# Reordered Vector-engine work in the closing RMSNorm: last residual sums, token statistics and scaled outputs of the two token halves

A Trainium2 kernel in raw Bass, reviewed for correctness before it was run.

## The reference

~~~python
import math
import jax, jax.numpy as jnp
from jax import lax
import numpy as np
D_MODEL = 1024
BATCH = 1
SEQ = 1024
DEPTH = 1
GLA_HEADS = 4
GLA_DK = 64
GLA_DV = 128
GLA_QK_WIDTH = GLA_HEADS * GLA_DK
GLA_WIDTH = GLA_HEADS * GLA_DV
GATE_RANK = 16
GATE_NORMALIZER = 16.0
CHUNK = 64
CONV_WIDTH = D_MODEL // 2
CONV_GROUPS = 8
CONV_K = 3
MIX_WIDTH = GLA_WIDTH + CONV_WIDTH
D_FF = int(math.ceil(8 * D_MODEL / 3 / 256) * 256)
NORM_EPS = 1e-6
COL_Q = GLA_QK_WIDTH
COL_K = GLA_QK_WIDTH
COL_V = GLA_WIDTH
COL_G = GLA_WIDTH
COL_A = GATE_RANK
COL_CB = CONV_WIDTH
COL_CC = CONV_WIDTH
COL_CH = CONV_WIDTH
IN_COLS = COL_Q + COL_K + COL_V + COL_G + COL_A + COL_CB + COL_CC + COL_CH
def rmsnorm(x, g):
    xf = x.astype(jnp.float32)
    y = xf * lax.rsqrt(jnp.mean(xf * xf, axis=-1, keepdims=True) + NORM_EPS)
    return (y * g.astype(jnp.float32)).astype(x.dtype)
def gla_chunked(q, k, v, log_a):
    bsz, seq, heads, dk = q.shape
    dv = v.shape[-1]
    n_chunks = seq // CHUNK
    def to_chunks(t):
        return t.astype(jnp.float32).reshape(bsz, n_chunks, CHUNK, heads, t.shape[-1]).transpose(1, 0, 3, 2, 4)
    q, k, v, log_a = to_chunks(q), to_chunks(k), to_chunks(v), to_chunks(log_a)
    b = jnp.cumsum(log_a, axis=-2)
    b_last = b[..., -1:, :]
    q_i = q * jnp.exp(b)
    k_i = k * jnp.exp(-b)
    k_s = k * jnp.exp(b_last - b)
    causal = jnp.tril(jnp.ones((CHUNK, CHUNK), dtype=bool))
    scores = jnp.einsum('nbhck,nbhsk->nbhcs', q_i, k_i)
    scores = jnp.where(causal, scores, 0.0)
    o_intra = jnp.einsum('nbhcs,nbhsv->nbhcv', scores, v)
    chunk_kv = jnp.einsum('nbhsk,nbhsv->nbhkv', k_s, v)
    chunk_decay = jnp.exp(b_last[..., 0, :])
    def step(state, inp):
        dec, kv_c = inp
        return dec[..., None] * state + kv_c, state
    state0 = jnp.zeros((bsz, heads, dk, dv), jnp.float32)
    _, state_prev = lax.scan(step, state0, (chunk_decay, chunk_kv))
    o_inter = jnp.einsum('nbhck,nbhkv->nbhcv', q_i, state_prev)
    o = o_intra + o_inter
    return o.transpose(1, 0, 3, 2, 4).reshape(bsz, seq, heads, dv)
def causal_depthwise_conv(u, w):
    seq = u.shape[1]
    u_pad = jnp.pad(u, ((0, 0), (CONV_K - 1, 0), (0, 0)))
    y = w[0] * u_pad[:, 0:seq]
    for j in range(1, CONV_K):
        y = y + w[j] * u_pad[:, j:j + seq]
    return y
def first_inputs(seed: int = 0) -> dict:
    key = jax.random.key(seed)
    ks = jax.random.split(key, 16)
    f32 = jnp.float32
    n = lambda k, shape, scale: (jax.random.normal(k, shape, f32) * scale)
    return {
        "x": n(ks[0], (BATCH, SEQ, D_MODEL), 1.0),
        "norm1_g": 1.0 + n(ks[1], (DEPTH, D_MODEL), 0.02),
        "w_in": n(ks[2], (DEPTH, D_MODEL, IN_COLS), D_MODEL ** -0.5),
        "w_gate_up": n(ks[3], (DEPTH, GATE_RANK, GLA_QK_WIDTH), GATE_RANK ** -0.5),
        "b_gate": n(ks[4], (DEPTH, GLA_QK_WIDTH), 0.01),
        "gla_norm_g": 1.0 + n(ks[5], (DEPTH, GLA_DV), 0.02),
        "conv_w": n(ks[6], (DEPTH, CONV_K, CONV_WIDTH), CONV_K ** -0.5),
        "w_out": n(ks[7], (DEPTH, MIX_WIDTH, D_MODEL), MIX_WIDTH ** -0.5),
        "norm2_g": 1.0 + n(ks[8], (DEPTH, D_MODEL), 0.02),
        "w_ffn_gate": n(ks[9], (DEPTH, D_MODEL, D_FF), D_MODEL ** -0.5),
        "w_ffn_up": n(ks[10], (DEPTH, D_MODEL, D_FF), D_MODEL ** -0.5),
        "w_ffn_down": n(ks[11], (DEPTH, D_FF, D_MODEL), D_FF ** -0.5),
        "norm_f_g": 1.0 + n(ks[12], (D_MODEL,), 0.02),
    }
def first_block(x, norm1_g, w_in, w_gate_up, b_gate, gla_norm_g, conv_w, w_out,
              norm2_g, w_ffn_gate, w_ffn_up, w_ffn_down, norm_f_g):
    bsz, seq, _ = x.shape
    splits = np.cumsum([COL_Q, COL_K, COL_V, COL_G, COL_A, COL_CB, COL_CC])
    for l in range(DEPTH):
        h = rmsnorm(x, norm1_g[l])
        proj = h @ w_in[l]
        p_q, p_k, p_v, p_g, p_a, c_b, c_c, c_h = jnp.split(proj, splits, axis=-1)
        q = p_q.reshape(bsz, seq, GLA_HEADS, GLA_DK) * (GLA_DK ** -0.5)
        k = p_k.reshape(bsz, seq, GLA_HEADS, GLA_DK)
        v = p_v.reshape(bsz, seq, GLA_HEADS, GLA_DV)
        gate_logits = (p_a @ w_gate_up[l] + b_gate[l]).astype(jnp.float32)
        log_a = (jax.nn.log_sigmoid(gate_logits) / GATE_NORMALIZER).reshape(bsz, seq, GLA_HEADS, GLA_DK)
        o = gla_chunked(q, k, v, log_a)
        o = rmsnorm(o, gla_norm_g[l]).astype(x.dtype)
        o = o * jax.nn.silu(p_g.reshape(bsz, seq, GLA_HEADS, GLA_DV))
        o_gla = o.reshape(bsz, seq, GLA_WIDTH)
        u = c_c * c_h
        o_conv = c_b * causal_depthwise_conv(u, conv_w[l])
        mixed = jnp.concatenate([o_gla, o_conv], axis=-1) @ w_out[l]
        x = x + mixed
        h2 = rmsnorm(x, norm2_g[l])
        ffn = (jax.nn.silu(h2 @ w_ffn_gate[l]) * (h2 @ w_ffn_up[l])) @ w_ffn_down[l]
        x = x + ffn
    return rmsnorm(x, norm_f_g)
CHUNK_2 = 128
A_WIDTH = D_MODEL
A_GROUPS = 8
A_GROUP_DIM = A_WIDTH // A_GROUPS
N_HEADS = 16
HEAD_DIM = 64
B_WIDTH = N_HEADS * HEAD_DIM
DILATED_PATTERNS = ((128, 1), (512, 4), (2048, 16))
BLOCK = 128
N_BRANCHES = 2
EPS = 1e-6
NEG_INF = -1e30
IN_COLS_2 = 3 * A_WIDTH + 4 * B_WIDTH + N_BRANCHES * D_MODEL
def rmsnorm_2(x, g):
    xf = x.astype(jnp.float32)
    y = xf * lax.rsqrt(jnp.mean(xf * xf, axis=-1, keepdims=True) + EPS)
    return (y * g.astype(jnp.float32)).astype(x.dtype)
def chunked_spatial_gating(u, v, w_s, b_s, g_v):
    Bn, S, _ = v.shape
    v = rmsnorm_2(v, g_v)
    vc = v.reshape(Bn, S // CHUNK_2, CHUNK_2, A_GROUPS, A_GROUP_DIM)
    causal = jnp.tril(jnp.ones((CHUNK_2, CHUNK_2), dtype=bool))
    w = jnp.where(causal[None], w_s, 0).astype(v.dtype)
    mixed = jnp.einsum('gts,bcsgd->bctgd', w, vc) + b_s.T[None, None, :, :, None]
    return u * mixed.reshape(Bn, S, A_WIDTH)
def dilated_pattern(q, k, v, slopes, window, dilation):
    Bn, H, S, Dh = q.shape
    L = S // dilation
    nback = window // dilation
    nb = -(-L // BLOCK)
    pad = nb * BLOCK - L
    def to_blocks(t):
        t = t.reshape(Bn, H, L, dilation, Dh).transpose(0, 1, 3, 2, 4)
        t = jnp.pad(t, ((0, 0), (0, 0), (0, 0), (0, pad), (0, 0)))
        return t.reshape(Bn, H, dilation, nb, BLOCK, Dh)
    qb, kb, vb = to_blocks(q), to_blocks(k), to_blocks(v)
    def with_prev(t):
        prev = jnp.pad(t, ((0, 0), (0, 0), (0, 0), (1, 0), (0, 0), (0, 0)))[:, :, :, :-1]
        return jnp.concatenate([prev, t], axis=4)
    kw, vw = with_prev(kb), with_prev(vb)
    qpos = jnp.arange(BLOCK)[:, None] + BLOCK
    kpos = jnp.arange(2 * BLOCK)[None, :]
    dist = qpos - kpos
    key_idx = (jnp.arange(nb)[:, None, None] - 1) * BLOCK + kpos[None]
    valid = (dist >= 0) & (dist <= nback) & (key_idx >= 0)
    s = jnp.einsum('bhrnqd,bhrnkd->bhrnqk', qb, kw) * (Dh ** -0.5)
    s = s - slopes[None, :, None, None, None, None] * (dist * dilation).astype(jnp.float32)
    s = jnp.where(valid[None, None, None], s, NEG_INF)
    m = jnp.max(s, axis=-1)
    p = jnp.exp(s - m[..., None])
    l = jnp.sum(p, axis=-1)
    o = jnp.einsum('bhrnqk,bhrnkd->bhrnqd', p, vw) / l[..., None]
    def from_blocks(t):
        t = t.reshape(Bn, H, dilation, nb * BLOCK, *t.shape[5:])[:, :, :, :L]
        t = jnp.moveaxis(t, 2, 3)
        return t.reshape(Bn, H, S, *t.shape[4:])
    return from_blocks(o), from_blocks(m), from_blocks(l)
def dilated_attention(q, k, v):
    Bn, S, _ = q.shape
    heads = lambda t: t.astype(jnp.float32).reshape(Bn, S, N_HEADS, HEAD_DIM).transpose(0, 2, 1, 3)
    qh, kh, vh = heads(q), heads(k), heads(v)
    slopes = 2.0 ** (-8.0 * jnp.arange(1, N_HEADS + 1, dtype=jnp.float32) / N_HEADS)
    outs = [dilated_pattern(qh, kh, vh, slopes, w, d) for (w, d) in DILATED_PATTERNS]
    m_all = jnp.max(jnp.stack([m for (_, m, _) in outs]), axis=0)
    alphas = [l * jnp.exp(m - m_all) for (_, m, l) in outs]
    num = sum(a[..., None] * o for a, (o, _, _) in zip(alphas, outs))
    o = num / sum(alphas)[..., None]
    return o.transpose(0, 2, 1, 3).reshape(Bn, S, B_WIDTH).astype(q.dtype)
def second_inputs(seed: int = 0) -> dict:
    key = jax.random.key(seed)
    ks = jax.random.split(key, 10)
    f32 = jnp.float32
    x = jax.random.normal(ks[0], (BATCH, SEQ, D_MODEL), f32)
    g_norm = 1.0 + 0.05 * jax.random.normal(ks[1], (DEPTH, D_MODEL), f32)
    w_in = jax.random.normal(ks[2], (DEPTH, D_MODEL, IN_COLS_2), f32) * D_MODEL ** -0.5
    w_s = jax.random.normal(ks[3], (DEPTH, A_GROUPS, CHUNK_2, CHUNK_2), f32) * CHUNK_2 ** -0.5
    b_s = 1.0 + 0.1 * jax.random.normal(ks[4], (DEPTH, A_GROUPS, CHUNK_2), f32)
    g_v = 1.0 + 0.05 * jax.random.normal(ks[5], (DEPTH, A_WIDTH), f32)
    w_proj_a = jax.random.normal(ks[6], (DEPTH, A_WIDTH, D_MODEL), f32) * A_WIDTH ** -0.5
    w_proj_b = jax.random.normal(ks[7], (DEPTH, B_WIDTH, D_MODEL), f32) * B_WIDTH ** -0.5
    w_out = jax.random.normal(ks[8], (DEPTH, D_MODEL, D_MODEL), f32) * D_MODEL ** -0.5
    g_final = 1.0 + 0.05 * jax.random.normal(ks[9], (D_MODEL,), f32)
    return {"x": x, "g_norm": g_norm, "w_in": w_in, "w_s": w_s, "b_s": b_s, "g_v": g_v,
            "w_proj_a": w_proj_a, "w_proj_b": w_proj_b, "w_out": w_out, "g_final": g_final}
def second_block(x, g_norm, w_in, w_s, b_s, g_v, w_proj_a, w_proj_b, w_out, g_final):
    splits = [A_WIDTH, 2 * A_WIDTH, 3 * A_WIDTH,
              3 * A_WIDTH + B_WIDTH, 3 * A_WIDTH + 2 * B_WIDTH,
              3 * A_WIDTH + 3 * B_WIDTH, 3 * A_WIDTH + 4 * B_WIDTH]
    for layer in range(DEPTH):
        h = rmsnorm_2(x, g_norm[layer])
        proj = h @ w_in[layer]
        a_u, a_v, a_gate, q, k, v, b_gate, gate_logits = jnp.split(proj, splits, axis=-1)
        y_a = chunked_spatial_gating(jax.nn.gelu(a_u), jax.nn.gelu(a_v),
                                     w_s[layer], b_s[layer], g_v[layer]) * jax.nn.silu(a_gate)
        y_b = dilated_attention(q, k, v) * jax.nn.silu(b_gate)
        g_a, g_b = jnp.split(jax.nn.sigmoid(gate_logits), N_BRANCHES, axis=-1)
        merged = g_a * (y_a @ w_proj_a[layer]) + g_b * (y_b @ w_proj_b[layer])
        x = x + merged @ w_out[layer]
    return rmsnorm_2(x, g_final)
def setup_inputs(seed=0):
    out = dict(first_inputs(seed))
    for name, value in second_inputs(seed + 1).items():
        if name != "x":
            out[name + "_2"] = value
    return out
def reference(
    x, norm1_g, w_in, w_gate_up, b_gate, gla_norm_g, conv_w, w_out, norm2_g, w_ffn_gate,
    w_ffn_up, w_ffn_down, norm_f_g, g_norm_2, w_in_2, w_s_2, b_s_2, g_v_2, w_proj_a_2,
    w_proj_b_2, w_out_2, g_final_2,
):
    x = first_block(
        x, norm1_g, w_in, w_gate_up, b_gate, gla_norm_g, conv_w, w_out, norm2_g, w_ffn_gate,
        w_ffn_up, w_ffn_down, norm_f_g,
    )
    return second_block(
        x, g_norm_2, w_in_2, w_s_2, b_s_2, g_v_2, w_proj_a_2, w_proj_b_2, w_out_2, g_final_2,
    )
_drawn_inputs = setup_inputs
def setup_inputs(seed=0):
    import zlib
    import numpy as np
    out = dict(_drawn_inputs(seed))
    spreads = {}
    factors = {'b_gate': 8.0,
     'gla_norm_g': 6.447,
     'norm2_g': 4.673,
     'norm_f_g': 2.711,
     'b_s_2': 8.289,
     'g_v_2': 24.472}
    for name, (base, spread) in spreads.items():
        noise = np.random.default_rng([zlib.crc32(name.encode()), seed]).standard_normal(out[name].shape)
        drawn = base * np.exp(spread * noise) if base else spread * noise
        out[name] = __import__('jax').numpy.asarray(drawn.astype(out[name].dtype))
    for name, factor in factors.items():
        out[name] = (out[name] * factor).astype(out[name].dtype)
    return out
~~~

## The kernel before

This version passed the check below.

Parts that the change does not touch are left out, as marked.

~~~python
import concourse.bass as bass
from concourse import mybir
from contextlib import ExitStack
import numpy as np
P = 128
D = 1024
S = 1024
KT = D // P
HALF = 512
EPS = 1e-6
GLA_HEADS, DK, DV, CHUNK, RANK = 4, 64, 128, 64, 16
NCH = S // CHUNK
NBLK = S // P
D_FF = 2816
HEADS, DH = 16, 64
PAIRS = HEADS // 2
U_A = 1
FIRST_W = (slice(0, 2), slice(2, 8))
U_Q, U_K, U_V, U_G = 1, 3, 5, 9
U_CONV = 13
U_OUT = 25
FFN = [(33, 8, 49), (57, 8, 73), (81, 6, 93)]
U_GU, TILES, DIRECT, DUOS = 33, 22, 6, 19
T_DUO = DIRECT // 2
U_DUO = U_GU + DIRECT
U_DOWN = U_DUO + 2 * DUOS
DOWN_TILES = (8, 8, 6)
U_W, V_DIRECT, V_DUOS = 101, 6, 17
V_DUO = U_W + V_DIRECT
U_ATT = V_DUO + 2 * V_DUOS
W_AV, W_QKV, W_AU = 101, 109, 133
U_PA, U_PB, U_WO = 173, 181, 189
UNITS = 197
V_G1, V_BG, V_GN, V_CW, V_G2, V_GF, V_H2, V_GV, V_FIN, V_SL = 0, 8, 10, 11, 23, 31, 39, 47, 55, 63
VECS = V_SL + HEADS
# ... lines 36 to 66 left out
AGAIN_PARTS = (slice(0, 2), slice(2, 4)), (slice(0, 4),)
# ... lines 68 to 109 left out
PE_STEPS = [
# ... lines 111 to 113 left out
PE_STEPS = [x.split("/") for x in PE_STEPS]
ACT_STEPS = [
# ... lines 116 to 118 left out
DVE_STEPS = [
# ... lines 120 to 122 left out
PE_REST = "//t0 t1//o0 t2//o1 t3//o2 t4//o3 t5//o4 t6//o5 t7//o6 o7".split("/")
ACT_REST = "X1 X2 O p0 X3 p1 X4 p2 X5 w p3 X6 p4 X7 p5 p6 p7"
DVE_REST = "X1 O p0 X2 p1 X3 p2 X4 p3 X5 p4 X6 p5 X7 z p6 p7"
# ... lines 126 to 131 left out
AT_Z = 3
AT_TURN = {6: (0, 1, 2, 3), 7: (4, 5, 6, 7), 8: (8, 9), 9: (10, 11)}
AT_KV = (10, 11)
AT_SCORES = (12, 17)
AT_O = (13, 15, 18, 20)
AT_NORM = (14, 16, 19, 21)
ENDED_BY_DVE, ENDED_BY_ACT = ((0, 1, 2, 4, 5, 7), (0, 1, 2, 4, 5, 6, 7)), ((3, 6), (3,))
STORED_BY_ACT = (2, 3, 6)
AT_SILU = 12
AT_SPLIT = {21: (0, 1, 2), 22: (3, 4), 23: (5, 6), 24: (7,)}
GD_ALL = 14
def two_blocks(nc, xT, weights, vecs, gate_up, mix_w, mix_b, dist, logm, ident, out):
    f32, f32r = mybir.dt.float32, mybir.dt.float32r
    ALU = mybir.AluOpType
    ACT = mybir.ActivationFunctionType
    ctx = ExitStack()
    with ctx:
# ... lines 149 to 158 left out
        XH = place("x_hi", [KT, S], f32r)
        XL = place("x_lo", [KT, S], f32r)
        WK = place("work", [20, S])
        XR = place("residual", [KT, S])
        wk, xr = at["work"], at["residual"]
        WR = place("w_raw", [2, KT, P])
        WH = place("w_hi", [2, KT, P], f32r)
        WL = place("w_lo", [2, KT, P], f32r)
        VEC = place("vectors", VECS)
        IDN = place("identity", P)
        ONES = place("ones", P)
        R = place("rstd", S)
        RT = place("rstd_tokens", [4, NBLK])
        GG = place("gain_product", KT)
        DEC = place("chunk_decay", [GLA_HEADS, NCH])
        STAT = place("softmax_stats", [4, 4])
        WGU = place("gate_up_split", 2 * P, f32r, rows=6 * RANK)
        RTH = place("rstd_tokens_hi", NBLK, f32r)
        RTL = place("rstd_tokens_lo", NBLK)
        RR = place("rstd_split", S, f32r, at["rstd"])
        TMP = 16
        WARM = 18
        MH = place("m_hi", [8, S], f32r, wk)
        ML = place("m_lo", [8, S], f32r, wk + 8 * 4 * S)
        VS = [place(f"gla_v_states{h}", [NCH, DV], f32, (xr, wk + U_V * 4096)[h // 2] + h % 2 * 8192)
              for h in range(GLA_HEADS)]
        KS = place("gla_k_s", [2, S], f32, xr + 4 * 4096)
        SC = place("gla_scores", [2, NBLK, P], f32, xr + 4 * 4096)
        KTOK = place("gla_k_tokens", [NBLK, GLA_HEADS * DK], f32, xr + 6 * 4096)
        ZE, ZZ, ZB = ([WK[:, c + j] for j in range(2)] for c in (13, 15, 17))
        RESET, GT = WK[:, 19], WK[:, 19]
        MIXED = [XR[:, 6], XR[:, 7], WK[:, U_V], WK[:, U_V + 1], WK[:, 13], WK[:, 14], WK[:, 15], WK[:, 19]]
        Q2 = place("att_q", S, f32, xr)
        K2 = place("att_k", S, f32, xr + 4096)
        VT = place("att_v", S, f32, xr + 8192)
        QS = place("att_q_split", S, f32r, xr + 12288)
        KH = place("att_k_hi", S, f32r, xr + 16384)
        KL = place("att_k_lo", S, f32r, xr + 20480)
        VHL = place("att_v_split", [2, NBLK, P], f32r, xr + 24576)
        DIST = place("distances", S, f32, wk)
        LOGM = place("log_counts", S, f32, wk + 4096)
        PB0 = place("att_p_early", [4, HALF], f32, wk + 2 * 4096)
        PB1 = place("att_p_late", [4, S], f32, wk + 4 * 4096)
        PH = place("att_p_hi", [2, HALF], f32r, wk + 8 * 4096)
        PL = place("att_p_lo", [2, HALF], f32r, wk + 9 * 4096)
        Y = place("att_y", S, f32, wk + 10 * 4096)
        MXL = place("att_mixed", S, f32, wk + 11 * 4096)
        BH = place("att_bias", S, f32, wk + 14 * 4096)
        OT = place("att_o_half", HALF, f32, wk + 15 * 4096)
        AG = place("att_a_gate", S, f32, wk + 16 * 4096)
        SBG = place("att_b_gate", S, f32, wk + 17 * 4096)
        GAB = place("att_gates", [2, S], f32, wk + 18 * 4096)
        XV, XHV, XLV = (t[:].rearrange("p (j e) s -> p e j s", e=2) for t in (XR, XH, XL))
        TX = place("x_sums_split", [3, 2, 4, HALF], f32r, wk)
        WRB = place("w_raw_b", [2, KT, P], f32, wk + 12 * 4096)
        WS = place("w_sums", [4, 4, P], f32, wk + 14 * 4096)
        GATE = WK[:, 16]
        UB = place("p1_p6", HALF, f32, wk + 19 * 4096)
        XSUM = place("x_sum", [4, HALF], f32, wk + 18 * 4096)
        B7, B5, B1, B6 = 2, 3, 0, 1
        ONE, TWO = WK[:, 16], WK[:, 17]
        VTOK, AVSUM = WK[:, 18], WK[:, 18]
        MIXES = place("mix_slices", [2, 2, P], f32, wk + 19 * 4096 + 2048)
        RIGHT_IN = place("x_even_right", [4, HALF], f32, wk + 4 * 4096)
        R1 = WK[:, 19]
        WKR = place("work_split", [20, S], f32r, wk)
        RAW_UP = place("gate_up_w", 2 * P, f32, wk + 14 * 4096, rows=6 * RANK)
        A_SPLIT = place("a_split", S, f32r, wk + 13 * 4096, rows=6 * RANK)
        GSQ_RAW, GSQ_HI, GSQ_LO = WK[:, 0], WKR[:, 18], WKR[:, 0]
        MIX_H = [WKR[:, t] for t in (9, 10, 11, 12, 2, 3, 4, 7)]
        MIX_L = [WKR[:, t] for t in (0, 1, U_V, U_V + 1, 13, 14, 15, 19)]
        PBS = [PB0, PB1]
        def psum(name, shape):
            return ctx.enter_context(nc.psum_tensor(name, shape, f32))
        PD = psum("dense", [P, 2, S])
        PA = psum("aux", [P, 4, HALF])
        def dram(name, n):
            return nc.dram_tensor(name, (n, P, S), f32, kind="Internal").ap()
# ... lines 237 to 241 left out
        d_right = nc.dram_tensor("kept_right", (P, 4, HALF), f32, kind="Internal").ap()
        def sem(name):
            return ctx.enter_context(nc.semaphore(name))
# ... lines 245 to 295 left out
        LD_GA, LD_GB, LD_X = 0, 16, 24
# ... lines 297 to 345 left out
        def _(sp):
# ... lines 347 to 526 left out
            for t in range(2):
                tok = slice(t * HALF, (t + 1) * HALF)
                for k in range(KT):
# ... lines 530 to 533 left out
                    else:
                        sp.wait_ge(fin, ENDED_BY_DVE[t].index(k) + len(ENDED_BY_DVE[0]) * t + 1)
                    sp.dma_start(out[k][:, tok], XR[:, k, tok]).then_inc(outs, 16)
            sp.wait_ge(outs, 16 * 2 * KT)
# ... lines 538 to 1002 left out
        def _(act):
# ... lines 1004 to 1521 left out
            for k in STORED_BY_ACT:
                if k in ENDED_BY_ACT[1]:
                    act.wait_ge(fin_act, len(ENDED_BY_ACT[0]) + ENDED_BY_ACT[1].index(k) + 1)
                else:
                    act.wait_ge(fin, len(ENDED_BY_DVE[0]) + ENDED_BY_DVE[1].index(k) + 1)
                act.dma_start(out[k][:, HALF:S], XR[:, k, HALF:S]).then_inc(outs, 16)
        @block.vector
        def _(dve):
# ... lines 1530 to 1605 left out
            def gla_gates(stage):
                for j in range(2):
                    q, k = WK[:, U_Q + j], WK[:, U_K + j]
                    E, Z, B = ZE[j], ZZ[j], ZB[j]
# ... lines 1610 to 1667 left out
            def gla_gate(h):
                O = MIXED[h]
# ... lines 1670 to 1675 left out
            for u in range(U_OUT):
                T, A = WK[:, TMP], WK[:, TMP + 1]
# ... lines 1678 to 1686 left out
                elif part == 1:
                    O = MIXED[4 + c]
# ... lines 1689 to 1697 left out
                else:
                    O = MIXED[4 + c]
# ... lines 1700 to 1867 left out
            V, U = RT[:, 0], RT[:, 3]
# ... lines 1869 to 1930 left out
                p, g = DUOS + q, group(q)
                if is_av(q - 1):
                    for k in (av_tile(q - 1), av_tile(q - 1) + 1):
                        add_square(SQ_V + k, k == 0, AVSUM)
                if is_au(q - 1):
                    gated_pair(q - 1)
                if g is not None:
                    if g == 0:
                        dve.wait_ge(rs, 5)
                    dve.scalar_tensor_tensor(XR[:, g], XR[:, g], vec(V_GV + g), R[:], ALU.mult, ALU.mult
                                             ).then_inc(avn, 1)
                if q == 5:
                    mean_recip(5)
                    diagonals_split(5, WKR[:, 18], RR[:])
                dve.wait_ge(prod, 6 * p + 4)
                dve.wait_ge(p1_kept, p + 1)
                dve.tensor_tensor(UB[:], UB[:], bank(B6), ALU.add).then_inc(joined, 1)
                dve.wait_ge(sp_t[1], puts(q))
                dve.wait_ge(joined, 4 * p + 1)
                dve.tensor_tensor(TWO[:, right], UB[:], bank(B7), ALU.add).then_inc(joined, 1)
                dve.wait_ge(joined, 4 * p + 2)
                dve.tensor_tensor(TWO[:, right], TWO[:, right], bank(B5), ALU.add).then_inc(joined, 1)
                if q == 0:
                    lo_again(7, 1, 1)
                if 0 < q < V_DUOS - 1:
                    weight_sums(p + 1)
                elif q:
                    dve.wait_ge(tab_in, 144)
                    dve.wait_ge(d_lo, 6 * p + 2)
                    head_bias(Pair(0), 0)
                    head_q(Pair(0), 0)
                    head_k(Pair(0), 0)
                dve.wait_ge(prod, 6 * p + 6)
                dve.tensor_tensor(TWO[:, left], UB[:], bank(B7), ALU.add).then_inc(joined, 1)
                if q == 0:
                    weight_sums(p + 1, 1)
                if g is not None:
                    dve.wait_ge(mix_mm, g + 1)
                    dve.tensor_tensor(XR[:, g].rearrange("p (b t) -> p b t", t=P),
                                      PA[:, 2:4].rearrange("p a (b t) -> p (a b) t", t=P),
                                      MIXES[:, g % 2, 1].unsqueeze(1).to_broadcast([P, NBLK, P]),
                                      ALU.add).then_inc(mixed, 1)
                if q == V_DUOS - 1:
                    dve.wait_ge(b_hi, again(7) + 1)
                    dve.tensor_tensor(XLV[:, 0, :, right], RIGHT_IN[:], XHV[:, 0, :, right].bitcast(f32),
                                      ALU.subtract).then_inc(b_lo, 1)
                dve.wait_ge(mm_done, units_before(p) + 2)
                dve.wait_ge(sp_t[0], puts(q))
                dve.tensor_tensor(ONE[:, right], UB[:], bank(B5), ALU.add).then_inc(evac, 2)
            gated_pair(V_DUOS - 1)
            def plain(u, dst):
                dve.wait_ge(mm_done, u.count(1))
                dve.tensor_copy(dst, PD[:, u.slot]).then_inc(evac, 1)
            def biased(pair, m, n):
                i, c0, w = chunks_of(m)[n]
                base, sb = steps_before(m), m % 2
                b, c = i - 4 * sb, c0 // HALF
                bank = 0 if sb and n % 2 else 2
                if n == 0 and sb == 0:
                    dve.wait_ge(bias, pair.count(2, m // 2 + 1))
                    dve.sem_inc(turns, 1)
                if c:
                    dve.wait_ge(ttr, pair.count(24, base + n))
                dve.wait_ge(s_ready, pair.count(24, base + n + 1))
                dve.sem_inc(turns, 1)
                u0 = S - P - i * P + c0
                dve.tensor_tensor_reduce(
                    out=PBS[sb][:, b, c0:c0 + w], in0=PA[:, bank, 0:w], in1=BH[:, u0:u0 + w],
                    scale=-1.0, scalar=(STAT[:, 0, b:b + 1] if c else 3.0e38), op0=ALU.add, op1=ALU.min,
                    accum_out=STAT[:, (1 if c == sb else 0), b:b + 1]).then_inc(ttr, 1)
            def normed(pair, m, b):
                sb = m % 2
                p = PBS[sb][:, b, 0:(4 * sb + b + 1) * P]
                n = pair.count(16, 4 * m + b + 1)
                dve.wait_ge(ex, n)
                dve.reciprocal(STAT[:, 3, b:b + 1], STAT[:, 2, b:b + 1]).then_inc(rl, 1)
                dve.wait_ge(rl, n)
                dve.tensor_scalar(p, p, STAT[:, 3, b:b + 1], None, ALU.mult).then_inc(pn, 1)
            def p_lo(pair, m, k):
                base, sb = steps_before(m), m % 2
                lo = max(0, k - 4 * sb) * P
                bank = k % 2 if sb else 1
                dve.wait_ge(ph, pair.count(24, base + k + 1))
                dve.tensor_tensor(PL[:, k % 2, lo:HALF], PA[:, bank, lo:HALF],
                                  PH[:, k % 2, lo:HALF].bitcast(f32), ALU.subtract).then_inc(pl, 1)
            def o_out(pair, m):
                h, sb = m // 2, m % 2
                dve.wait_ge(o_half, pair.count(4, m + 1))
                if m == 0:
                    dve.wait_ge(sp_x, pair.count(16, 16 * KT))
                dve.tensor_tensor(Y[h * DH:(h + 1) * DH, sb * HALF:(sb + 1) * HALF], PA[0:DH, 3],
                                  OT[0:DH], ALU.add).then_inc(yh, 1)
            def gated_lo(k):
                lo_part(k, XR[:, k % 6], 32 + k + 1, 0.5)
            def gate(pair, m):
                if m < 2:
                    T = (AG[:], SBG[:])[m]
                    dve.wait_ge(g_act, pair.count(4, m + 1))
                    dve.scalar_tensor_tensor(T, T, 1.0, WK[:, 12 + pair.unit(m).slot], ALU.add, ALU.mult
                                             ).then_inc(gated, 1)
            def stage(pair, m, before=None, done=None, head=True):
                if m == 1 and not done:
                    dve.wait_ge(sp_mx[3], 32)
                for kind, n in steps(DVE_STEPS[m % 2], bool(before), bool(done), head, m < 2):
                    if kind == "r":
                        biased(pair, m, n)
                    elif kind == "n":
                        if n == 3 and is_last(pair, m):
                            gated_lo(0)
                        normed(pair, m, n)
                    elif kind == "l":
                        p_lo(*before, n)
                    elif kind == "O":
                        o_out(*done)
                    elif kind == "b":
                        head_bias(*after(pair, m))
                    elif kind == "q":
                        head_q(*after(pair, m))
                    elif kind == "k":
                        head_k(pair, m // 2)
                    elif kind == "z":
                        u = before[0].unit(before[1])
                        if before[1] >= 2:
                            dve.wait_ge(g_act, before[0].count(4, before[1] - 1))
                        plain(u, WK[:, 12 + u.slot])
                    elif kind == "m":
                        gate(*before)
                    elif kind == "v" and m == 1:
                        dve.wait_ge(v_hi, pair.count(2, n + 1))
                        blk = VHL[:, :, 4 * n:4 * n + 4].rearrange("p h b d -> p b h d")
                        dve.tensor_tensor(blk[:, :, :, DH:P],
                                          PA[:, n].rearrange("p (b h d) -> p b h d", h=2, d=DH),
                                          blk[:, :, :, 0:DH].bitcast(f32), ALU.subtract).then_inc(v_lo, 1)
            all_stages(dve, stage)
            final = Pair(PAIRS - 1)
            for kind, k in steps(DVE_REST):
                if kind == "O":
                    o_out(final, 2)
                elif kind == "p":
                    p_lo(final, 3, k)
                elif kind == "z":
                    dve.wait_ge(g_act, final.count(4, 2))
                    plain(final.unit(3), WK[:, 12 + final.unit(3).slot])
                elif kind == "X":
                    gated_lo(k)
            o_out(final, 3)
            def loaded(n):
                dve.wait_ge(ld[n % 2], 16 * (n // 2 + 1))
                return WK[:, TMP + n % 2]
            for k in range(KT):
                n = LD_GA + 2 * k + 1
                u = Unit(U_PA + k)
                dve.wait_ge(mm_done, u.c + 1)
                src = loaded(n - 1)
                dve.scalar_tensor_tensor(XR[:, k], src, 1.0, PD[:, u.slot], ALU.add, ALU.mult
                                         ).then_inc(evac, 1)
                lo_part(k, WK[:, TMP + n % 2], 22 + k + 1, 0.5, H=MH, L=ML, made=mh, ready=m_ready)
            for k in range(KT):
                u = Unit(U_PB + k)
                src = loaded(LD_GB + k)
                dve.wait_ge(mm_done, u.c + 1)
                T = WK[:, TMP + 2]
                dve.scalar_tensor_tensor(T, src, 1.0, PD[:, u.slot], ALU.add, ALU.mult).then_inc(evac, 1)
                dve.wait_ge(evac, u.c + 1)
                dve.tensor_tensor(XR[:, k], XR[:, k], T, ALU.add).then_inc(m1, 1)
                dve.wait_ge(m1, k + 1)
                lo_part(k, XR[:, k], 40 + k + 1, 0.5)
            for k in range(KT):
                u = Unit(U_WO + k)
                src = loaded(LD_X + k)
                if k == 0:
                    dve.wait_ge(r1_in, 16)
                dve.scalar_tensor_tensor(src, src, vec(V_GF + k), R1, ALU.mult, ALU.mult).then_inc(x_sc, 1)
                dve.wait_ge(x_sc, KT + k + 1)
                if k < KT - 2:
                    dve.wait_ge(mm_done, u.c + 1)
                    dve.tensor_tensor(XR[:, k], PD[:, u.slot], src, ALU.add).then_inc(evac, 1)
                    add_square(SQ_END + k, k == 0, WK[:, 0], WK[:, 2 + k % 2])
            def ended(t, tiles):
                tok = slice(t * HALF, (t + 1) * HALF)
                for k in tiles:
                    dve.scalar_tensor_tensor(XR[:, k, tok], XR[:, k, tok], vec(V_FIN + k), PA[:, 3 * t],
                                             ALU.mult, ALU.mult).then_inc(fin, 1)
            def result(t, m):
                tok = slice(t * HALF, (t + 1) * HALF)
                dve.wait_ge(*((mm_done, U_WO + m + 1) if t else (last_half, m - 5)))
                dve.tensor_tensor(XR[:, m, tok], PD[:, (U_WO + m) % 2, tok], WK[:, TMP + (LD_X + m) % 2, tok], ALU.add
                                  ).then_inc(evac, 1)
            def add_half(n, t, m):
                tok = slice(t * HALF, (t + 1) * HALF)
                add_square(SQ_END + n, False, WK[:, 0, tok], WK[:, 2 + m % 2, tok])
            result(0, 6)
            result(0, 7)
            add_half(6, 0, 6)
            add_half(7, 0, 7)
            left, right = RT[:, 2, 0:4], RT[:, 3, 4:8]
            dve.wait_ge(ss, 6)
            chain(dve.tensor_scalar(left, PA[:, 0, 0:4], 1.0 / D, EPS, ALU.mult, ALU.add))
            dve.reciprocal(left, left).then_inc(rr, 1)
            diagonals(6, WK[:, 1], range(4))
            dve.wait_ge(spr, 6)
            ended(0, ENDED_BY_DVE[0][:3])
            result(1, 6)
            add_half(8, 1, 6)
            ended(0, ENDED_BY_DVE[0][3:])
            dve.wait_ge(ss, 7)
            chain(dve.tensor_scalar(RT[:, 0, 4:8], PA[:, 1, 4:8], 1.0 / D, EPS, ALU.mult, ALU.add))
            result(1, 7)
            dve.wait_ge(ss, 8)
            chain(dve.scalar_tensor_tensor(right, PA[:, 0, 4:8], 1.0 / D, RT[:, 0, 4:8], ALU.mult, ALU.add))
            dve.reciprocal(right, right).then_inc(rr, 1)
            diagonals(7, WK[:, 1], range(4, 8))
            dve.wait_ge(spr, 8)
            ended(1, ENDED_BY_DVE[1])
def kernel(**inputs):
    import concourse.bacc as bacc
    from concourse.bass_utils import run_bass_kernel_spmd
    f = {k: np.asarray(v) for k, v in inputs.items()}
    def columns(w):
        k, n = w.shape
        t = w.reshape(k // P, P, n // P, P).transpose(2, 1, 0, 3)
        if k < D:
            t = np.concatenate([t, np.zeros((n // P, P, (D - k) // P, P), w.dtype)], axis=2)
        return t.reshape(n // P, P, KT * P)
    w_in, w2 = f["w_in"][0], f["w_in_2"][0]
    edges = np.cumsum([0, 256, 256, 512, 512, RANK, 512, 512, 512])
    q, k, v, g, a, cb, cc, ch = (w_in[:, edges[i]:edges[i + 1]] for i in range(8))
    a = np.concatenate([a, np.zeros((D, P - RANK), a.dtype)], axis=1)
    conv = np.stack([columns(cc), columns(ch), columns(cb)], axis=1).reshape(12, P, D)
    parts = [columns(a), columns(q), columns(k), columns(v), columns(g), conv, columns(f["w_out"][0])]
    gate, up, down = columns(f["w_ffn_gate"][0]), columns(f["w_ffn_up"][0]), f["w_ffn_down"][0]
    tile = 0
    for _, tiles, _ in FFN:
        parts.append(np.stack([gate[tile:tile + tiles], up[tile:tile + tiles]], axis=1).reshape(2 * tiles, P, D))
        parts.append(columns(down[tile * P:(tile + tiles) * P]))
        tile += tiles
    au, av, agate, q, k, v, bgate, ga, gb = (columns(w2[:, i * D:(i + 1) * D]) for i in range(9))
    parts += [av, np.stack([q, k, v], axis=1).reshape(24, P, D), au,
              np.stack([agate, bgate, ga, gb], axis=1).reshape(32, P, D),
              columns(f["w_proj_a_2"][0]), columns(f["w_proj_b_2"][0]), columns(f["w_out_2"][0])]
    weights = np.concatenate(parts)
    assert weights.shape[0] == UNITS
    def tall(x):
        return x.reshape(-1, P).T
    slopes = -np.exp2(-8.0 * np.arange(1, HEADS + 1) / HEADS).astype(np.float32)
    cw = f["conv_w"][0].reshape(3, 4, P).transpose(2, 1, 0).reshape(P, 12)
    vecs = np.concatenate([tall(f["norm1_g"]), tall(f["b_gate"]), tall(f["gla_norm_g"]), cw, tall(f["norm2_g"]),
                           tall(f["norm_f_g"]), tall(f["g_norm_2"]), tall(f["g_v_2"]), tall(f["g_final_2"]),
                           np.broadcast_to(slopes, (P, HEADS))], axis=1)
    d = np.arange(P)[:, None] + (S - P) - np.arange(S)[None, :]
    count = sum(((d % r == 0) & (d <= w)).astype(np.float64) for w, r in ((128, 1), (512, 4), (2048, 16)))
    count = count * (d >= 0)
    logm = np.where(count > 0, np.log(np.maximum(count, 1)), -1e30).astype(np.float32)
    dist = np.where(count > 0, d, 0).astype(np.float32)
    arrays = {
        "xT": f["x"][0].T.reshape(KT, P, S), "weights": weights, "vecs": vecs, "gate_up": f["w_gate_up"][0],
        "mix_w": f["w_s_2"][0].transpose(2, 0, 1).reshape(P, D),
        "mix_b": np.broadcast_to(f["b_s_2"].reshape(1, D), (P, D)),
        "dist": dist, "logm": logm, "ident": np.eye(P, dtype=np.float32),
    }
    arrays = {k: np.ascontiguousarray(v) for k, v in arrays.items()}
    nc = bacc.Bacc("TRN2", target_bir_lowering=False, num_devices=1)
    aps = [nc.dram_tensor(k, v.shape, mybir.dt.from_np(v.dtype), kind="ExternalInput").ap()
           for k, v in arrays.items()]
    out = nc.dram_tensor("out", (KT, P, S), mybir.dt.float32, kind="ExternalOutput").ap()
    two_blocks(nc, *aps, out)
    r = run_bass_kernel_spmd(nc, [arrays], core_ids=[0])
    return np.ascontiguousarray(np.asarray(r.results[0]["out"]).reshape(D, S).T).reshape(1, S, D)
~~~

## The change

The tail finishes the second block's residual sum and applies the final RMSNorm in two token halves, with the Vector engine sharing work with TensorE and ScalarE. The edit moves `result(1, 6)` ahead of the wait for the left half's spread rstd, so the Vector engine has useful work while TensorE broadcasts it. It also splits the six left-half output scalings into groups of two, three and one. They then fill the waits for squares and token sums, and `result(1, 7)` starts earlier.

~~~diff
--- before.py
+++ after.py
@@ -2127,16 +2127,17 @@
             dve.wait_ge(ss, 6)
             chain(dve.tensor_scalar(left, PA[:, 0, 0:4], 1.0 / D, EPS, ALU.mult, ALU.add))
             dve.reciprocal(left, left).then_inc(rr, 1)
             diagonals(6, WK[:, 1], range(4))
+            result(1, 6)
             dve.wait_ge(spr, 6)
-            ended(0, ENDED_BY_DVE[0][:3])
-            result(1, 6)
+            ended(0, ENDED_BY_DVE[0][:2])
             add_half(8, 1, 6)
-            ended(0, ENDED_BY_DVE[0][3:])
+            ended(0, ENDED_BY_DVE[0][2:5])
             dve.wait_ge(ss, 7)
             chain(dve.tensor_scalar(RT[:, 0, 4:8], PA[:, 1, 4:8], 1.0 / D, EPS, ALU.mult, ALU.add))
             result(1, 7)
+            ended(0, ENDED_BY_DVE[0][5:])
             dve.wait_ge(ss, 8)
             chain(dve.scalar_tensor_tensor(right, PA[:, 0, 4:8], 1.0 / D, RT[:, 0, 4:8], ALU.mult, ALU.add))
             dve.reciprocal(right, right).then_inc(rr, 1)
             diagonals(7, WK[:, 1], range(4, 8))
~~~

## The check

The check is the build for the chip, then a run in the instruction-level simulator with its race detector on. The run must end, and the outputs must be finite and agree with the reference within bounds. The ways it can end:

A. it passes
B. a data race: two accesses to the same memory (SBUF, PSUM or DRAM) that nothing orders, a PSUM bank conflict among them
C. a semaphore race: a wait that different increments can meet, or an increment or clear that is not ordered with a wait and can change what the wait sees
D. deadlock or hang: instructions wait on each other for ever, whether the build finds the cycle, the simulator stops, or the run times out
E. NaN or inf turns up in an output or on the way
F. wrong values: finite, but they differ from the reference by more than the check allows
G. a read of memory that was never written or still holds another tile's data, or an access out of bounds
H. the build refuses the kernel: no space, an operand or instruction that the hardware rules do not allow, or a check of the builder such as low-precision accumulation
I. the chip stops the program with an error

## The review, before the run

**Coverage and counts of `ended(0, …)`.** `ENDED_BY_DVE[0]` is (0, 1, 2, 4, 5, 7). The slices `[:2]`, `[2:5]` and `[5:]` give 0, 1, then 2, 4, 5, then 7. Each tile is scaled once, in the old order.

All six `fin` increments still precede `ended(1, …)`. SP's wait `ENDED_BY_DVE[t].index(k) + len(ENDED_BY_DVE[0]) * t + 1` still names the right tile. So does ScalarE's `len(ENDED_BY_DVE[0]) + ENDED_BY_DVE[1].index(k) + 1`. Safe.

**`evac` order.** The sequence remains (0,6), (0,7), (1,6), (1,7), so any waiter that counts `evac` sees the same meaning. Safe.

**`result(1, 6)` moved up.**
- It waits for `mm_done` ≥ 189 + 7 = 196, then reads `PD[:, 1, HALF:]` and `WK[:, 16, HALF:]` and writes `XR[:, 6, HALF:]`.
- The left-half scaling and store of tile 6 use `XR[:, 6, 0:HALF]`, which is disjoint.
- `diagonals(6, …)` has already been issued, so TensorE's spread does not depend on this result. No cycle is visible.
- `add_half(8, 1, 6)` still follows `result(1, 6)`.

**SBUF scratch.** `RT[:, 0, 4:8]`, `RT[:, 2, 0:4]` and `RT[:, 3, 4:8]` are disjoint. The two `diagonals` calls fill different block ranges of `WK[:, 1]`. The `chain` calls keep their order. Arithmetic and shapes are unchanged, and nothing new is read before it is written.

**PSUM bank 0 of `PA`.** This is the place that deserves the least trust.
- `ended(0, …)` reads `PA[:, 3 * t]` with t = 0, which is all 512 columns of `PA[:, 0]`, the spread left rstd.
- The eighth token sum is read from `PA[:, 0, 4:8]`, so TensorE writes those columns of the same bank before `ss` reaches 8.
- That write must come after every left-half scaling has read the bank.

In the old order, all six Vector scalings preceded `result(1, 7)`. No `add_half` follows for tile 7's right half, so the eighth sum appears to come from its square directly. The square needs `XR[:, 7, HALF:]`, which `result(1, 7)` releases through `evac`. The chain from result to square to token sum therefore ordered the bank-0 write after the Vector reads, even with no TensorE wait on `fin`.

The new order puts `ended(0, ENDED_BY_DVE[0][5:])` after `result(1, 7)`. The `evac` increment that releases the square no longer covers tile 7's left-half scaling. That scaling can read `PA[:, 0]`, columns 4 to 7 included, while TensorE writes them.

The Vector engine's `wait_ge(ss, 8)` comes after the scaling is issued and does nothing to hold TensorE back. The Trainium skill's PSUM page says that concurrent access by two engines to one bank and quadrant is a collision even at different addresses. Here the addresses overlap as well.

Only a TensorE wait for `fin` ≥ 6 before the eighth sum would close this. The TensorE block is not shown, and the diff adds no such wait. The old order made one unnecessary. Using bank 0 for this sum also fits a design that took the bank to be free by then.

**Deadlock.** If TensorE does wait for `fin` ≥ 6, the position matters. Before the eighth sum it is satisfiable, because tile 7's scaling precedes `wait_ge(ss, 8)`. Before the seventh sum it would hang, because the Vector engine now waits for `ss` ≥ 7 with only five increments made. The seventh sum goes to `PA[:, 1, 4:8]`, so a `fin` wait there is unlikely.

**Numerics.** If the accesses do overlap, columns 4 to 7 of the left rstd could be replaced by sums of squares. The detector should report the unordered pair first.

Chances: A 37%, B 48%, C 2%, D 8%, E 0.5%, F 2.5%, G 1%, H 0.5%, I 0.5%.

Forecast: B

## The result

The version failed with a data race.

~~~text
PsumBankConflict: PSUM bank conflict (core 0): PE WRITE(aux) and the earlier DVE READ(aux) both use PSUM bank 4, partitions 0-31, and nothing orders them: the earlier instruction is DVE instruction #1808 and engine PE is only synchronized with DVE instructions through #1807. Two engines may not access one 2048-byte PSUM bank within the same 32-partition quadrant at the same time, reads included and whether or not their bytes overlap (here partitions 0-127 on DVE and 0-127 on PE): the bank is one single-ported RAM per partition and the hardware does not arbitrate. On trn2 the NEFF runs to completion and NRT reports TRAINIUM_NC_ERROR_TYPE_PSUM_COLLISION (NRT_EXEC_COMPLETED_WITH_ERR, code 1004), a colliding read can return corrupted data and a colliding Activation or DVE write is mostly dropped; measured for every pairing of a PE write, an Activation read or write and a DVE read or write in one block, clean across quadrants and across banks. Order the two with a semaphore wait, or put them on different banks. (neuron-cc's scheduler fences such pairs, in a pass concourse does not run; Tile serializes the accesses to each PSUM bank.)
Prior Instruction I-15971 : DVE TensorScalarPtr out=[dt.float32@residual_52_set+7168:[[8192, 128], [1, 512]]] in=[dt.float32@residual_52_set+7168:[[8192, 128], [1, 512]], dt.float32@vectors_56_set+62:[[79, 128], [1, 1]], dt.float32@aux_set:[[2048, 128], [1, 512]]] op0=AluOpType.mult reverse0=False op1=AluOpType.mult reverse1=False apply_transpose=False is_tensor_scalar_addr=False is_scalar_tensor_tensor=True is_tensor_tensor_scan=False negate_second_output=False  update:S[fin]++1
Current Instruction I-10965 :  PE Matmult wait:S[sq]>=50 out=[dt.float32@aux_set+4:[[2048, 128], [1, 1]]] in=[dt.float32@ones_58_set:[[128, 128], [1, 1]], dt.float32@work_51_set+3584:[[20480, 128], [1, 128]]] start_tensor_calc=True stop_tensor_calc=True tile_size=(128, 128) tile_position=(0, 0) 
~~~

## The repair

A later version passed the same check. Against the failing version:

~~~diff
--- before.py
+++ after.py
@@ -2126,23 +2126,22 @@
             left, right = RT[:, 2, 0:4], RT[:, 3, 4:8]
             dve.wait_ge(ss, 6)
             chain(dve.tensor_scalar(left, PA[:, 0, 0:4], 1.0 / D, EPS, ALU.mult, ALU.add))
             dve.reciprocal(left, left).then_inc(rr, 1)
             diagonals(6, WK[:, 1], range(4))
             result(1, 6)
             dve.wait_ge(spr, 6)
             ended(0, ENDED_BY_DVE[0][:2])
             add_half(8, 1, 6)
-            ended(0, ENDED_BY_DVE[0][2:5])
+            ended(0, ENDED_BY_DVE[0][2:])
             dve.wait_ge(ss, 7)
             chain(dve.tensor_scalar(RT[:, 0, 4:8], PA[:, 1, 4:8], 1.0 / D, EPS, ALU.mult, ALU.add))
             result(1, 7)
-            ended(0, ENDED_BY_DVE[0][5:])
             dve.wait_ge(ss, 8)
             chain(dve.scalar_tensor_tensor(right, PA[:, 0, 4:8], 1.0 / D, RT[:, 0, 4:8], ALU.mult, ALU.add))
             dve.reciprocal(right, right).then_inc(rr, 1)
             diagonals(7, WK[:, 1], range(4, 8))
             dve.wait_ge(spr, 8)
             ended(1, ENDED_BY_DVE[1])
 def kernel(**inputs):
     import concourse.bacc as bacc
     from concourse.bass_utils import run_bass_kernel_spmd
~~~

## Which parts matter

Each of these was run through the same check:

- only the part of the repair at lines 2135 to 2135 (from `ended(0, ENDED_BY_DVE[0][2:5])`) of the failing version: failed with a data race ("RaceCondition: Single-core race (core 0) / WRITE(residual_52) without proper synchronization with prior op READ(residual_52) that updates outs to 128, but this WRITE only waited on outs >= 0. The prior op is SDMA packets on HWDGE queue of SP (qSPDynamicHW) engines 0,1,2,3,4,5,6,7,8,9,10,11,12,13,14,15 (#397 on engine 0). / Prior Instruction I-801 :  SP DMACopy wait:S[fin]>=6 out=[dt.float32@out_set+917504:[[1024, 128], [1, 512]]] in=[dt.float32@residual_52_set+7168:[[8192, 128], [1, 512]]] queue=qSPDynamicHW mode=Copy oob_is_err=True cce_op=AluOpType.byp")
- only the part of the repair at lines 2139 to 2139 (from `ended(0, ENDED_BY_DVE[0][5:])`) of the failing version: deadlocked ("DeadlockException: Deadlock detected! / simulate(): machine quiescent with 5 timeline(s) still parked — deadlock: /   core 0 I-15991: parked on SemWait { wait: SyncWait { sync_type: semaphore, id: 97, ant_name: Some("barrier_Pool_Activation_PE_DVE_SP_release"), wait_mode: sem_ge_imm, wait_value: Some(1), wait_reg: None }, receive_overhead_ns: 4 }")

## Why

The fault is the place of `ended(0, ENDED_BY_DVE[0][5:])`, after `result(1, 7)`. That slice holds tile 7 only. Its instruction reads `PA[:, 3 * t]` with t = 0, which is all 512 columns of `PA[:, 0]`.

The tool's operands identify both sides.

- The earlier instruction writes `residual_52_set+7168`. 7168 is 7 × 1024, so it is the left half of `XR[:, 7]`. It reads vector column 62 = `V_FIN` + 7 and 512 columns of `aux`. This is the left-half scaling of tile 7.
- The later instruction is a matmul that writes one column at `aux_set+4`, that is `PA[:, 0, 4]`. Its operand at `work_51_set+3584` is 3 × 1024 + 512, the first 128 columns of the right half of `WK[:, 3]`. This is a token sum of a right-half square, one of those the Vector engine later reads as `PA[:, 0, 4:8]` after `dve.wait_ge(ss, 8)`.
- `dense` fills four banks (2 × 1024 fp32 per partition), so `PA[:, 0]` is bank 4, as the message says.

The printed wait on that matmul is `S[sq]>=50`, and TensorE is ordered after DVE instructions only through #1807. The conflicting read is #1808. In code order the instruction just before tile 7's scaling is the add in `result(1, 7)`. That fits a chain in which this add's `evac` increment releases the square, and the square releases the matmul. Nothing in that chain covers an instruction issued after the add. The Vector engine's own wait for `ss` ≥ 8 holds only the Vector engine.

Before the change all six left-half scalings stood ahead of `result(1, 7)`. The same chain therefore ordered them before the bank was rewritten, with no wait by TensorE for `fin` ≥ 6 ahead of that matmul.

The repair changes `[2:5]` to `[2:]` and deletes the `[5:]` line. Together the two lines move tile 7's scaling back ahead of `result(1, 7)`. This is a cure: the read is again before an instruction that TensorE is known to be ordered after.

Neither line works alone.

- With only `[2:]`, tile 7 is scaled twice. The SP store of its left half waits for `fin` ≥ 6, and the second scaling then writes `XR[:, 7, 0:HALF]` while that store may be reading it. The tool reports this race.
- With only the deletion, tile 7's left half is never scaled. `fin` then ends at 5 + 7 = 12. SP's wait formula gives 6 + 6 + 1 = 13 for tile 7's right half. In code order the Vector engine has issued its last `fin` increment in `ended(1, ENDED_BY_DVE[1])`, so SP waits for an increment that never comes. The printed tool line names only a parked end barrier, so SP as the first waiter is worked out from the code.

The earlier position of `result(1, 6)` and the `[:2]` slice remain in the passing version and have nothing to do with the fault.

The evidence does not settle which engine makes the square behind `sq` = 50. Nor does it show whether the bank conflict would also have been reported in the first part run, where another race came first.

## On a chip

The fault is real on a chip whenever the two accesses overlap in time: the Trainium skill's PSUM page says a TensorE write against a VectorE read in one bank and quadrant raises a collision error (status 1004) and can return wrong data to the reader. Here the columns also overlap, so even without a collision the scaling could read sums of squares in columns 4 to 7 of the left rstd. How often the two would overlap on hardware is not shown.

## The review in hindsight

The forecast was right, and the deciding step was to ask what had ordered the bank-0 rewrite before the change. The review traced it: "The chain from result to square to token sum therefore ordered the bank-0 write after the Vector reads, even with no TensorE wait on `fin`." It then saw that "The `evac` increment that releases the square no longer covers tile 7's left-half scaling." The tool's #1807 and #1808 fit that boundary, and the matmul's printed wait is on `sq` alone.

The review also inferred that the eighth sum comes from the square directly, because no `add_half` follows for tile 7's right half. The matmul's operand, in the right half of `WK[:, 3]`, fits this.

The one open point was a possible TensorE wait on `fin` in code left out above, and the review named it as such. One sentence is too narrow: besides a TensorE wait, a wait for `fin` ≥ 6 by another engine that makes the square would also have closed the gap. The rest of the argument holds.

## What to carry to other kernels

When an instruction is moved past one that increments a semaphore, list what that increment was silently ordering: every earlier read by the same engine may have relied on it. Check each PSUM bank the moved instruction reads for its next writer, and find the wait that puts that writer after the new position. A later wait by the reading engine does not hold the writer back. When a slice moves between two calls, change both ends together, since one end alone repeats or drops a tile and shifts the semaphore counts.
